# A change to a kernel

A Trainium2 kernel in raw Bass. Each change is traced through the code before it is run; then its result is given, and at the end why.

## The inputs

From the reference program:

~~~python
D_MODEL = 1024
BATCH = 1
SEQ = 1024
DEPTH = 1
DEC_BATCH = 8
DEC_SEQ = 8
PAST_LEN = 1024
PAGE_SIZE = 128
HEAD_DIM = 64
NSA_HEADS = 8
NSA_KV_HEADS = 2
NSA_GROUP = NSA_HEADS // NSA_KV_HEADS
CMP_BLOCK = 32
CMP_STRIDE = 16
CMP_HIDDEN = 2 * HEAD_DIM
SEL_BLOCK = 64
N_SELECT = 16
WINDOW = 512
FOX_HEADS = 8
N_BUCKETS = 32
MAX_DISTANCE = 128
D_FF = 2816
CONV_W = 3
PLE_DIM = 256
Q_BLOCK = 128
ALPHA = (2.0 * DEPTH) ** 0.25
BETA = (8.0 * DEPTH) ** -0.25
LN_EPS = 1e-5
NSA_Q_W = NSA_HEADS * HEAD_DIM
NSA_KV_W = NSA_KV_HEADS * HEAD_DIM
NSA_GATE_W = NSA_HEADS * 3
FOX_W = FOX_HEADS * HEAD_DIM
IN_SPLITS = (NSA_Q_W, 6 * NSA_KV_W, NSA_GATE_W, FOX_W, FOX_W, FOX_W, FOX_HEADS, D_MODEL, D_MODEL)
D_IN = sum(IN_SPLITS)
kernel_name = "hybrid_nsa_fox_decoder_step"
~~~

The reference program's inputs, by name, type and shape:

~~~text
x_prompt: float32 [1, 1024, 1024]
x_sample: float32 [8, 8, 1024]
p_prompt: float32 [1, 1, 1024, 256]
p_sample: float32 [1, 8, 8, 256]
cache_fox_kv: float32 [1, 80, 128, 2, 8, 64]
cache_fox_logf: float32 [1, 80, 128, 8]
cache_nsa_kv: float32 [1, 80, 128, 4, 2, 64]
state_nsa_win: float32 [1, 8, 512, 2, 2, 64]
state_ffn_conv: float32 [1, 8, 2, 2816]
page_table: int32 [8, 8]
w_in: float32 [1, 1024, 4896]
b_forget: float32 [1, 8]
nsa_cmp_pe: float32 [1, 2, 32, 64]
nsa_cmp_w1: float32 [1, 2, 32, 64, 128]
nsa_cmp_w2: float32 [1, 2, 128, 64]
rel_bias: float32 [32, 8]
w_branch_a: float32 [1, 512, 1024]
w_branch_b: float32 [1, 512, 1024]
w_out: float32 [1, 1024, 1024]
ln1_g: float32 [1, 1024]
ln1_b: float32 [1, 1024]
ln2_g: float32 [1, 1024]
ln2_b: float32 [1, 1024]
w_ffn_up: float32 [1, 1024, 2816]
w_ffn_gate: float32 [1, 1024, 2816]
ffn_conv_w: float32 [1, 3, 2816]
ffn_conv_b: float32 [1, 2816]
w_ffn_down: float32 [1, 2816, 1024]
w_ple: float32 [1, 256, 1024]
w_ple_gate: float32 [1, 1024, 1024]
~~~

## The kernel

This version passes the check below. Parts that the changes do not touch are left out, as marked.

~~~python
from contextlib import ExitStack
import concourse.bass as bass
from concourse import mybir
F32 = mybir.dt.float32
I32 = mybir.dt.int32
ALU = mybir.AluOpType
ACT = mybir.ActivationFunctionType
P = 128
D = 1024
KD = D // P
T = 1024
NREQ, TQ = 8, 8
# ... lines 13 to 17 left out
RP = NT * P
NTP = T // P
# ... lines 20 to 23 left out
WINDOW = 512
# ... lines 25 to 32 left out
FLOOR = 1.0e29
# ... lines 34 to 42 left out
CMP, SLC, WIN, FOX = 0, 1, 2, 3
# ... lines 44 to 68 left out
class EarlyLayout:
    def __init__(self, arena):
# ... lines 71 to 84 left out
        self.bias_slc = view(arena, 0, 2, 2, T)
        self.bias_fox, self.diag_fox, self.causal = view(arena, 4224, 2, 2, T), view(arena, 8320, 2, 4, P), view(arena, 9344, P)
        self.probs, self.probs_cmp = view(arena, 9472, 3, 2, T), view(arena, 15616, 2, 2, 64)
        self.fkT, self.fv = view(arena, 15872, 4, T), view(arena, 19968, NTP, FW)
        self.kcT, self.vc = view(arena, 24064, 64), view(arena, 24128, P, rows=64)
        self.nmax, self.sums = view(arena, 24256, 4, 2, 2), view(arena, 24272, 4, 2)
        self.bias_win = view(arena, 25088, 2, 2, WINDOW + P)
        self.keyT, self.v_slc, self.v_win = view(arena, 27648, 2, T), view(arena, 29696, NTP, P), view(arena, 30720, NTP, P)
def query_place(keep, kind, g):
    place = keep.qfT if kind == FOX else keep.qT
    return place[:, g, 0:KD * P].rearrange("p (k n) -> p k n", k=KD)
def query_weights(eng, keep, io, g):
    w_in = io["w_in"][0].rearrange("(k p) f -> p k f", p=P)
    for kvh in range(NKVH):
        c = C_NQ + kvh * NG * HD + g * HD
        eng.dma_start(query_place(keep, SLC, g)[:, :, kvh * HD:(kvh + 1) * HD], w_in[:, :, c:c + HD]).then_inc(keep.wn_in[g], 16)
    eng.dma_start(query_place(keep, FOX, g), w_in[:, :, C_FQ + g * P:C_FQ + (g + 1) * P]).then_inc(keep.wf_in[g], 16)
def slc_bias(eng, at, io, turn, there):
    for j in range(2):
        for half in range(2):
            eng.dma_start(at.bias_slc[:, half, j, :], bias_tile(io, half * NG + 2 * turn + j, False, P - T, P, T)).then_inc(there[j], 16)
# ... lines 106 to 113 left out
def project_rows(k, keep, io):
# ... lines 115 to 174 left out
    def rows_tensor(pe):
# ... lines 176 to 186 left out
        def two_pieces(i, low, high):
            t0, m = tiles[i]
            for c in range(KD):
                for n, q in ((low, 0), (high, HD)):
# ... lines 191 to 270 left out
def bias_tile(io, h, masked, first, rows, width):
    row = io["bias_rows"][h if isinstance(h, int) else bass.ds(h, 1)]
    return bass.AP(row.tensor, row.offset + (NDIST if masked else 0) + DIST0 + first, [[2 * NDIST - 1, rows], [1, width]])
def load_compressor(eng, io, cw, there):
    for kv in range(2):
        eng.dma_start(cw.w1[:, kv], io["nsa_cmp_w1"][0, kv].rearrange("(l two) d k -> (two d) l k", two=2)).then_inc(there, 16)
        eng.dma_start(cw.w2[:, kv], io["nsa_cmp_w2"][0, kv]).then_inc(there, 16)
        eng.dma_start(cw.pe[:, kv], io["nsa_cmp_pe"][0, kv].rearrange("(l two) d -> (two d) l", two=2), allow_slow_non_contiguous=True).then_inc(there, 16)
# ... lines 279 to 296 left out
def prepare_prompt(k, keep, io, rows):
# ... lines 298 to 300 left out
    with ExitStack() as local:
# ... lines 302 to 322 left out
        def _(sp):
# ... lines 324 to 333 left out
            src = io["o_nsa_kv"][0:T, 0:256].rearrange("(r q two) (c d) -> r two q c d", q=P, two=2, d=HD)
# ... lines 335 to 343 left out
            for b in range(NREQ):
                sp.dma_start(past[b * 8:(b + 1) * 8, PAST:PAST + TQ],
                             bass.AP(io["o_logf"].tensor, (T + b * TQ) * 8, [[1, 8], [8, TQ]]), allow_slow_non_contiguous=True).then_inc(new_in, 16)
# ... lines 347 to 364 left out
        def _(pe):
            rows_tensor(pe)
            def queries(g, first, kind, there, ready, saved):
                pe.wait_ge(there, 32 if kind == SLC else 16)
                if g:
                    pe.wait_ge(saved, g)
                for b, (t0, n) in enumerate(BLOCKS):
                    for c in range(KD):
                        mm = pe.matmul(ps[:, first + b, 0:n], query_place(keep, kind, g)[:, c, :], keep.xT[:, c, t0:t0 + n],
                                       start=(c == 0), stop=(c == KD - 1))
                mm.then_inc(ready, 1)
            def nsa(g):
                queries(g, 4, SLC, keep.wn_in[g], nsa_ready, nsa_saved)
            def fox(g):
                queries(g, 1, FOX, keep.wf_in[g], fox_ready, fox_saved)
# ... lines 380 to 414 left out
        def _(act):
            rows_scalar(act)
            def save(g):
                act.wait_ge(nsa_ready, g + 1)
                nc.scalar.activation(keep.qT[:, g, 0:726].rearrange("p (b n) -> p b n", b=2), ps[:, 4:6, 0:363], ACT.Copy, scale=SCALE)
                nc.scalar.activation(keep.qT[:, g, 726:R], ps[:, 6, 0:R - 726], ACT.Copy, scale=SCALE).then_inc(nsa_saved, 1)
# ... lines 421 to 423 left out
            nc.scalar.activation(ln[:], e[:], ACT.Ln, bias=1.0).then_inc(act_done, 1)
# ... lines 425 to 430 left out
            save(0)
# ... lines 432 to 438 left out
            save(1)
            save(2)
            act.wait_ge(hid_ready, 1)
            act.wait_ge(pb_saved, 1)
            for kv in range(2):
                nc.scalar.activation(cw.hid[:, kv].rearrange("p h n -> p (h n)"),
                                     ps[:, HIGH, kv * 2 * CMP_N:(kv + 1) * 2 * CMP_N], ACT.Gelu_apprx_tanh,
                                     bias=keep.cmp_bias[:, kv:kv + 1]).then_inc(hid_saved, 1)
            save(3)
        @block.vector
        def _(dve):
# ... lines 450 to 455 left out
            def save(g):
                dve.wait_ge(fox_ready, g + 1)
                nc.vector.tensor_scalar(keep.qfT[:, g, 0:726].rearrange("p (b n) -> p b n", b=2), ps[:, 1:3, 0:363], SCALE, None, ALU.mult)
                nc.vector.tensor_scalar(keep.qfT[:, g, 726:R], ps[:, 3, 0:R - 726], SCALE, None, ALU.mult).then_inc(fox_saved, 1)
# ... lines 460 to 475 left out
            nc.vector.tensor_tensor(z[:], keep.ff[:], bf[:].rearrange("p (o h) -> p o h", o=1).broadcast_to([P, NT, 8]),
                                    ALU.add).then_inc(z_done, 1)
# ... lines 478 to 482 left out
            step(nc.vector.tensor_scalar(w[:], e[:], 1.0, None, ALU.add))
# ... lines 484 to 489 left out
            save(0)
            dve.wait_ge(logfT_done, 2)
            dve.wait_ge(table_set, 2)
            nc.vector.tensor_tensor_scan(neg_c[:], one[0:8].broadcast_to([8, T]), logfT[:, 0:T], 0.0, ALU.mult,
                                         ALU.subtract).then_inc(sums_done, 1)
            dve.wait_ge(cw_in, 16 * COMPRESSOR_DMAS)
            for l in range(16):
                for kv in range(2):
# ... lines 498 to 500 left out
                    elif (l, kv) != (15, 1):
                        step(nc.vector.scalar_tensor_tensor(out=acc, in0=row, scalar=weight, in1=acc, op0=ALU.mult, op1=ALU.add))
                    else:
                        nc.vector.scalar_tensor_tensor(out=acc, in0=row, scalar=weight, in1=acc, op0=ALU.mult,
                                                       op1=ALU.add).then_inc(pe_weighted, 1)
# ... lines 506 to 508 left out
            save(1)
# ... lines 510 to 513 left out
            save(2)
# ... lines 515 to 523 left out
            nc.vector.tensor_copy(keep.vc[0:CMP_N, :], ps[0:CMP_N, HIGH, HD:HD + P]).then_inc(kcvc_saved, 1)
class Pair:
    def __init__(self, n, turn, i, branch, j):
        self.n, self.turn, self.i, self.branch, self.j = n, turn, i, branch, j
        self.g = 2 * turn + j
        done = self.done = turn * NTP + TILE_ORDER.index(i)
        self.group = 4 * done + GROUPS.index(branch)
        if branch == CMP:
            self.k0, self.width = 0, 8 * i + 7
            self.slot, self.buf, self.freed = j, done % 2, self.group - 8 + 1
        else:
            big = BIG.index(branch)
            self.k0, self.width = 0, (i + 1) * P
            if branch == WIN:
                self.k0 = max(0, i - WINDOW // P) * P
                self.width = (i + 1) * P - self.k0
            self.slot = (6 * done + 2 * big + j) % 3
            self.buf = (3 * done + big) % 2
            before = GROUPS.index(BIG[big - 2]) + 4 * (done - (big < 2))
            self.freed = before + 1
        self.tiles = [(self.k0 // P + t, s, w) for t, (s, w) in enumerate(split(self.width, P))]
        self.wide = self.width > 512
        self.chunks = split(len(self.tiles), 4)
TILE_ORDER = (6, 0, 5, 1, 4, 2, 3, 7)
FIRST_TILE, LAST_TILE = TILE_ORDER[0], TILE_ORDER[-1]
ORDER = ((CMP, 0), (SLC, 0), (SLC, 1), (WIN, 0), (CMP, 1), (WIN, 1), (FOX, 0), (FOX, 1))
# ... lines 550 to 556 stand in the diff
def turn_bank(p, c, half):
    return TURN_BANKS[(2 * (TURNED_BEFORE[p.n] + c) + half) % 3]
def pair_no(turn, i, branch, j):
    return (turn * NTP + TILE_ORDER.index(i)) * 8 + ORDER.index((branch, j))
def prompt_attention(k, keep, io):
    nc, ps, bank = k.nc, k.ps, k.bank
    with ExitStack() as local:
        at = keep.early
        bias_slc, bias_win, bias_fox, diag_fox, causal = at.bias_slc, at.bias_win, at.bias_fox, at.diag_fox, at.causal
        probs, probs_cmp, nmax, sums = at.probs, at.probs_cmp, at.nmax, at.sums
        spare = keep.xT[:].rearrange("p c n -> p (c n)")
        probsT = spare[:, 0:8 * T].rearrange("p (b t h j q) -> p b t h j q", b=2, t=NTP, h=2, j=2)
        probsT_cmp = spare[:, 8 * T:9 * T].rearrange("p (b t h j q) -> p b t h j q", b=2, t=1, h=2, j=2)
        (mask_in, win_in, fox_in, scores_ready, half_max, logits_done, exp_done, guarded, inverse_ready,
         diag_ready, normed, turned_a, turned_b, saved_a, saved_b, pv_done, nsa_saved, fox_saved) = k.sems(
            "mask_in", "win_bias_in", "fox_bias_in", "scores_ready", "half_max", "logits_done",
            "exp_done", "sum_guarded", "inverse_ready", "diag_ready", "normed", "pa_turned_a", "pa_turned_b",
            "pa_saved_a", "pa_saved_b", "pv_done", "pa_nsa_saved", "pa_fox_saved")
        slc_in = keep.slc_in
        queries_ready, queries_a, queries_b = k.sems("fox3_ready", "fox3_saved_a", "fox3_saved_b")
        query_banks = TURN_BANKS
        keep.cw_in, = k.sems("cw_in_r")
        keep.k_in = k.sems(*(f"k_pages{s}_in" for s in range(4)))
        ahead = RequestLayout(keep, keep.arena)
        win_copied, zero_set = k.sems("win_copied", "zero_set")
        (keep.raw_in, keep.neg_c_in, keep.const_in, keep.filled_in, keep.queries_ready, keep.neg_c_ready) = k.sems(
            "raw_in_r", "neg_c_in", "const_in_r", "filled_in", "queries_ready", "neg_c_ready")
        def scores_at(p, half, s=0, w=None):
            base = half * 1024 + (0 if p.wide else (p.n % 2) * 512)
            return bank[:, base + s:base + s + (p.width if w is None else w)]
        def probs_of(p, half, s=0, w=None):
            return (probs_cmp if p.branch == CMP else probs)[:, p.slot, half, s:s + (p.width if w is None else w)]
        def turned_of(p):
            return (probsT_cmp if p.branch == CMP else probsT)[:, p.buf]
        block = local.enter_context(nc.Block())
        @block.sync
        def _(sp):
            sp.dma_start(causal[:], io["c_causal"]).then_inc(mask_in, 16)
            for turn in range(2):
                if turn:
                    sp.wait_ge(logits_done, 2 * pair_no(0, LAST_TILE, CMP, 1) + 2)
                    slc_bias(sp, at, io, turn, slc_in)
                if turn:
                    sp.wait_ge(logits_done, 2 * pair_no(0, LAST_TILE, WIN, 1) + 2)
                for half in range(2):
                    for j in range(2):
                        sp.dma_start(bias_win[:, half, j, :],
                                     bias_tile(io, half * NG + 2 * turn + j, True, -WINDOW, P, WINDOW + P)).then_inc(win_in, 16)
                if turn:
                    sp.wait_ge(logits_done, 2 * pair_no(0, LAST_TILE, FOX, 1) + 2)
                for half in range(2):
                    for j in range(2):
                        row = io["neg_sums"][4 * turn + 2 * j + half:4 * turn + 2 * j + half + 1, :]
                        sp.dma_start(bias_fox[:, half, j, :], bass.AP(row.tensor, row.offset, [[0, P], [1, T]])).then_inc(fox_in, 16)
                if turn == 0:
                    sp.dma_start(io["o_win_sample"][:, 0:WINDOW - TQ, :],
                                 io["state_nsa_win"][0].rearrange("b t k h d -> b t (k h d)")[:, TQ:WINDOW, :]).then_inc(win_copied, 16)
                    sp.dma_start(io["o_win_sample"][:, WINDOW - TQ:WINDOW, :],
                                 io["o_win_rows"][T:R, :].rearrange("(b t) c -> b t c", t=TQ)).then_inc(win_copied, 16)
# ... lines 616 to 635 left out
            sp.wait_ge(logits_done, 2 * pair_no(1, LAST_TILE, CMP, 1) + 2)
            compressor_weights(sp, ahead, io, keep.cw_in)
            sp.wait_ge(logits_done, 2 * pair_no(1, LAST_TILE, WIN, 1) + 2)
            for p in range(4):
                key_pages(sp, ahead, io, keep.first_ids, 0, p, keep.k_in)
            sp.wait_ge(logits_done, 2 * NPAIR)
# ... lines 642 to 644 left out
        def _(pe):
            def scores(p):
                wait_for = p.n if p.wide or (p.n and PAIRS[p.n - 1].wide) else p.n - 1
                if wait_for > 0:
                    pe.wait_ge(logits_done, 2 * wait_for)
                pieces = split(p.width)
                for s, w in pieces:
                    cols = slice(p.k0 + s, p.k0 + s + w)
                    for half in range(2):
                        rows = slice(half * HD, (half + 1) * HD)
                        q = (keep.qfT if p.branch == FOX else keep.qT)[rows, p.g, p.i * P:(p.i + 1) * P]
                        if p.branch == FOX:
                            keys = keep.fkT[rows, p.g, cols]
                        elif p.branch == CMP:
                            keys = keep.kcT[rows, cols]
                        else:
                            keys = keep.keyT[rows, 0 if p.branch == SLC else 1, cols]
                        mm = pe.matmul(scores_at(p, half, s, w), q, keys, start=True, stop=True)
                        if s + w == p.width:
                            mm.then_inc(scores_ready, 1)
            def turn(p, c):
                t0, m = p.chunks[c]
                for half, turned, saved in ((0, turned_a, saved_b), (1, turned_b, saved_a)):
                    if c == 0:
                        pe.wait_ge(normed, 2 * p.n + half + 1)
                    if TURNED_BEFORE[p.n] + c + half >= 2:
                        pe.wait_ge(saved, TURNED_BEFORE[p.n] + c + half - 1)
                    for x, (kt, s, w) in enumerate(p.tiles[t0:t0 + m]):
                        mm = pe.transpose(ps[0:w, turn_bank(p, c, half), x * P:(x + 1) * P], probs_of(p, half, s, w), keep.ident[:])
                    mm.then_inc(turned, 1)
            def weighted_values(p, part):
                last = len(p.tiles) - 1
                cut = (last + 2) // 2
                some = list(enumerate(p.tiles))[part * cut:(part + 1) * cut]
                if p.branch != FOX and not some:
# ... lines 680 to 683 left out
                done = p.done
                if p.branch == FOX:
                    if part == 0:
                        pe.wait_ge(nsa_saved, done + 1)
                    for j in (part,):
                        for x, (kt, s, w) in enumerate(p.tiles):
                            for half in range(2):
                                h = 2 * (2 * p.turn + j) + half
# ... lines 692 to 694 left out
                else:
                    if p.branch == SLC and part == 0 and done:
                        pe.wait_ge(fox_saved, done)
                    for x, (kt, s, w) in some:
                        for half in range(2):
                            v = keep.vc[0:w, :] if p.branch == CMP else (keep.v_slc if p.branch == SLC else keep.v_win)[:, kt, :]
                            mm = pe.matmul(ps[half * HD:(half + 1) * HD, 6, 0:256], v[:, half * HD:(half + 1) * HD],
                                           turned[0:w, x, half].rearrange("p j q -> p (j q)"),
                                           start=(p.branch == SLC and x == 0), stop=(p.branch == WIN and x == last))
                if part == 1 if p.branch == FOX else some[-1][0] == last:
                    mm.then_inc(pv_done, 1)
            def values_beside(n):
                for part in (1, 0):
                    q = n - 1 - part
                    if 0 <= q < NPAIR and PAIRS[q].j == 1:
                        weighted_values(PAIRS[q], part)
            def last_queries(b):
                t0, n = BLOCKS[b]
                for c in range(KD):
                    mm = pe.matmul(ps[:, query_banks[b], 0:n], query_place(keep, FOX, NG - 1)[:, c, :], keep.xT[:, c, t0:t0 + n],
                                   start=(c == 0), stop=(c == KD - 1))
                mm.then_inc(queries_ready, 1)
            pe.wait_ge(keep.wf_in[NG - 1], 16)
            scores(PAIRS[0])
            scores(PAIRS[1])
            last_queries(0)
            scores(PAIRS[2])
            last_queries(1)
# ... lines 723 to 772 stand in the diff
                nc.vector.tensor_scalar(s, s, TINY, None, ALU.max).then_inc(guarded, 1)
                dve.wait_ge(guarded, p.n + 1)
                nc.vector.reciprocal(s, s).then_inc(inverse_ready, 1)
            def save(p, c):
                t0, m = p.chunks[c]
                w = p.tiles[t0][2]
                dve.wait_ge(turned_b, TURNED_BEFORE[p.n] + c + 1)
                if c == 0 and p.j == 0 and p.freed > 0:
                    dve.wait_ge(pv_done, p.freed)
                nc.vector.tensor_copy(turned_of(p)[0:w, t0:t0 + m, 1, p.j, :],
                                      ps[0:w, turn_bank(p, c, 1), 0:m * P].rearrange("p (t q) -> p t q", t=m)).then_inc(saved_b, 1)
            def save_queries(b):
# ... lines 785 to 804 stand in the diff
                act.wait_ge(logits_done, 2 * p.n + half + 1)
                x = probs_of(p, half)
                nc.scalar.activation(x, x, ACT.Exp, bias=nmax[:, p.n % 4, half, 0:1], scale=-1.0,
                                     accum_out=sums[:, p.n % 4, half:half + 1]).then_inc(exp_done, 1)
            def save(p, c):
                t0, m = p.chunks[c]
                w = p.tiles[t0][2]
                act.wait_ge(turned_a, TURNED_BEFORE[p.n] + c + 1)
                if c == 0 and p.j == 0 and p.freed > 0:
                    act.wait_ge(pv_done, p.freed)
                nc.scalar.copy(turned_of(p)[0:w, t0:t0 + m, 0, p.j, :],
                               ps[0:w, turn_bank(p, c, 0), 0:m * P].rearrange("p (t q) -> p t q", t=m)).then_inc(saved_a, 1)
            def save_out(p):
                heads, cols = slice(2 * p.turn, 2 * p.turn + 2), slice(p.i * P, (p.i + 1) * P)
                act.wait_ge(pv_done, p.group + 1)
                if p.branch == WIN:
# ... lines 821 to 842 stand in the diff
        @block.gpsimd
        def _(pool):
            def set_diagonal(p):
                if p.i == FIRST_TILE:
                    pool.wait_ge(fox_in, 64 * p.turn + 64)
                if p.done % NTP >= 2:
                    pool.wait_ge(logits_done, 2 * pair_no(p.turn, TILE_ORDER[p.done % NTP - 2], FOX, 1) + 2)
                nc.gpsimd.tensor_tensor(diag_fox[:, p.done % 2], bias_fox[:, :, :, p.i * P:(p.i + 1) * P].rearrange("p h j n -> p (h j) n"),
                                        causal[:].rearrange("p (o n) -> p o n", o=1).broadcast_to([P, 4, P]),
                                        ALU.add).then_inc(diag_ready, 1)
            nc.gpsimd.memset(ahead.q_nsa, 0.0).then_inc(zero_set, 1)
            nc.gpsimd.memset(ahead.same, 0.0).then_inc(zero_set, 1)
            nc.gpsimd.memset(ahead.fox_new, NEG).then_inc(zero_set, 1)
            pool.wait_ge(zero_set, 3)
            nsa_queries(nc, keep, ahead, 0, keep.queries_ready)
            pool.wait_ge(keep.queries_ready, 4)
            pool.wait_ge(mask_in, 16)
            for p in PAIRS:
                if p.branch == WIN and p.j == 0:
                    set_diagonal(p)
                pool.wait_ge(inverse_ready, p.n + 1)
                for half in range(2):
                    x = probs_of(p, half)
                    gate = 1.0 if p.branch == FOX else keep.gates[:, p.i, half * 12 + p.g * 3 + p.branch:half * 12 + p.g * 3 + p.branch + 1]
                    nc.gpsimd.tensor_scalar(x, x, sums[:, p.n % 4, half:half + 1], gate, ALU.mult, ALU.mult).then_inc(normed, 1)
            pool.wait_ge(keep.filled_in, 32)
            pool.wait_ge(keep.neg_c_in, 16)
            pool.wait_ge(normed, 2 * NPAIR)
            nc.gpsimd.tensor_tensor(ahead.neg_c[:, PAST:PAST + 64], ahead.neg_c[:, PAST:PAST + 64], ahead.fox_new[:, 56:120],
                                    ALU.add).then_inc(keep.neg_c_ready, 1)
# ... lines 873 to 883 left out
class Layout:
    def __init__(self, keep, arena):
# ... lines 886 to 911 left out
        self.sig, self.part = at(31232, 2, 2, 363), at(32684, 2, 363)
# ... lines 913 to 919 left out
        self.up = [old(1, 1026 * e, 2 + T) for e in range(2)]
# ... lines 921 to 974 left out
class Ring:
    BANKS = (0, 1, 2)
    def __init__(self):
# ... lines 978 to 980 left out
        self.done = [sum(1 for x in self.engine[:i + 1] if x == self.engine[i]) for i in range(len(self.order))]
    def bank(self, n, name):
        return self.BANKS[self.index[n, name] % 3]
class RequestLayout:
    def __init__(self, keep, arena):
        xT = keep.xT[:].rearrange("p c n -> p (c n)")
        def cut(flat):
            spot = [0]
            def at(*shape, to=None):
# ... lines 990 to 994 left out
                part = flat[:, spot[0]:spot[0] + n]
                spot[0] += n
                if len(shape) == 1:
                    return part
                names = " ".join("abcd"[:len(shape)])
                return part.rearrange(f"p ({names}) -> p {names}", **{"abcd"[j]: s for j, s in enumerate(shape[:-1])})
# ... lines 1001 to 1010 left out
        self.bias_slc, self.slc_new = at(PAST + TQ), at(P)
        self.bias_win, self.win_new = at(WINDOW + TQ), at(P)
        self.p_slc, self.p_win = at(PAST + 64), at(WINDOW + 64)
        self.pT_win, self.pT_cmp, self.pT_slc, self.o_nsa = at(5, P), at(P), at(9, P), at(P)
        self.importance, self.pick, self.block_mask = at(17), at(16), at(16)
        self.nmax, self.part, self.sums, self.coef = at(4), at(6), at(4), at(4)
# ... lines 1017 to 1029 left out
        self.winT, self.p_cmp = at(2, WINDOW), at(64)
        self.q_fox = at(2, 2, 320)
def compressor_weights(sp, at, io, there):
    for kv in range(2):
        sp.dma_start(at.w1[:, kv], io["nsa_cmp_w1"][0, kv].rearrange("(l two) d k -> (two d) l k", two=2)).then_inc(there, 16)
# ... lines 1035 to 1042 left out
def raw_page(sp, at, io, ids, n, r, p, there):
    sp.dma_start(at.raw[(p % 2) * 64:(p % 2) * 64 + 64, r, p // 2, :, :],
                 nsa_page(io, ids[n, r, p])[:, 0:384].rearrange("(q two) c -> q two c", two=2)).then_inc(there, 16)
def nsa_queries(nc, keep, at, n, there):
    for r in range(2):
        tok = slice(T + (2 * n + r) * TQ, T + (2 * n + r + 1) * TQ)
# ... lines 1049 to 1061 left out
def request_attention(k, keep, io, arena, x_back, m_there):
# ... lines 1063 to 1086 left out
    with nc.Block() as block:
        @block.sync
        def _(sp):
# ... lines 1090 to 1099 left out
            def values(n, p):
# ... lines 1101 to 1103 left out
                elif n or p >= 4:
# ... lines 1105 to 1150 left out
            for half in range(2):
                sp.wait_ge(fox_pv, 2 * N_ - 1 + half)
                part = slice(half * 4 * RP, (half + 1) * 4 * RP)
                sp.dma_start(flat[:, part], io["x_turned"][:, part]).then_inc(x_back[half], 16)
        @block.gpsimd
        def _(pool):
            def queries(n):
                for r in range(2):
                    tok = slice(T + (2 * n + r) * TQ, T + (2 * n + r + 1) * TQ)
# ... lines 1160 to 1173 left out
            for n in range(N_ + 1):
                if 0 < n < N_:
                    pool.wait_ge(neg_c_in, 16 * n + 16)
                    nc.gpsimd.tensor_tensor(at.neg_c[:, PAST:PAST + 64], at.neg_c[:, PAST:PAST + 64],
                                            at.fox_new[:, first_of(n):first_of(n) + 64], ALU.add).then_inc(neg_c_ready, 1)
                    pool.wait_ge(neg_c_ready, n + 1)
                if n == 0:
                    pool.wait_ge(fox_logits, 1)
                    for r in range(2):
                        for h in range(8):
                            rows = slice(r * 64 + h * 8, r * 64 + h * 8 + 8)
                            pool.dma_start(at.bias_slc[rows, :], bias_tile(io, h, 0, -PAST, TQ, PAST + TQ)).then_inc(bias_in, 16)
                            pool.dma_start(at.bias_win[rows, :], bias_tile(io, h, 1, -WINDOW, TQ, WINDOW + TQ)).then_inc(bias_in, 16)
                    pool.wait_ge(bias_in, 16 * BIASES)
                    for r in range(2):
                        half = slice(r * 64, (r + 1) * 64)
                        for dst, src, w in ((at.slc_new, at.bias_slc, PAST), (at.win_new, at.bias_win, WINDOW)):
                            nc.gpsimd.tensor_copy(dst[half, 56 + 8 * r:64 + 8 * r], src[half, w:w + TQ]).then_inc(set_ready, 1)
                    pool.wait_ge(set_ready, 7)
                else:
                    pool.wait_ge(picked, n)
                    nc.gpsimd.tensor_tensor(at.p_slc[:, 0:PAST].rearrange("p (j n) -> p j n", n=SEL),
                                            at.bias_slc[:, 0:PAST].rearrange("p (j n) -> p j n", n=SEL),
                                            at.block_mask.rearrange("p (j o) -> p j o", o=1).broadcast_to([P, 16, SEL]),
                                            ALU.add).then_inc(slc_biased, 1)
# ... lines 1199 to 1202 left out
        def _(pe):
            at_entry = [0]
            def enter(n, name):
# ... lines 1206 to 1208 left out
                if e >= 3:
                    pe.wait_ge(used[ring.engine[e - 3]], ring.done[e - 3])
                return ring.BANKS[e % 3]
            def consumed(n, name):
                e = ring.index[n, name]
                pe.wait_ge(used[ring.engine[e]], ring.done[e])
            def turn(b, col, rows, src):
                kk = src.shape[0]
                return pe.transpose(ps[0:rows, b, col:col + kk], src, keep.ident[0:kk, 0:kk])
            def keys(n, p):
                pe.wait_ge(k_in[p % 4], 32 * (2 * n + p // 4 + 1))
                for r in range(2):
                    b = enter(n, f"k{p}{'ab'[r]}")
                    for c in range(4):
                        mm = turn(b, c * P, P, at.pages[:, p % 4, r, c * P:(c + 1) * P])
# ... lines 1224 to 1245 left out
            def raw_turns(n, kv):
                if kv == 0:
                    pe.wait_ge(raw_in, 256 * (n + 1))
                for par in range(2):
                    for r in range(2):
                        b = enter(n, f"raw{kv}{par}{'ab'[r]}")
                        for pp in range(4):
                            mm = turn(b, pp * P, P, at.raw[:, r, pp, par, kv * P:(kv + 1) * P])
                        mm.then_inc(ring_filled, 1)
            def slc_turns(n):
                for x in range(2):
                    for r in range(2):
                        b = enter(n, f"slc{x}{'ab'[r]}")
                        for j in range(4):
                            mm = turn(b, j * P, P, at.raw[:, r, 2 * x + j // 2, j % 2, 256:384])
                        mm.then_inc(ring_filled, 1)
            def win_turns(n):
                pe.wait_ge(win_in, 32 * (n + 1))
                for r in range(2):
                    b = enter(n, f"win{'ab'[r]}")
                    for j in range(4):
                        mm = turn(b, j * P, P, at.win[:, r, j, 0:P])
                    mm.then_inc(ring_filled, 1)
            def prob_turns(n, name, probs, tiles):
                b = enter(n, name)
                for x, j in enumerate(tiles):
                    mm = turn(b, x * P, P, probs[:, j * P:(j + 1) * P])
                mm.then_inc(ring_filled, 1)
            def new_prob_turns(n, name, probs, w):
                b = enter(n, name)
                turn(b, 0, w, probs).then_inc(ring_filled, 1)
# ... lines 1277 to 1371 left out
            for n in range(N_ + 1):
# ... lines 1373 to 1417 left out
                if late:
                    pe.wait_ge(nsa_saved, n)
                    b = enter(m, "out_nsa")
                    turn(b, 0, P, at.o_nsa).then_inc(ring_filled, 1)
# ... lines 1422 to 1443 left out
        def _(act):
            def save(n, name, dst, src):
                e = ring.index[n, name]
                assert ring.engine[e] == 0
                act.wait_ge(ring_filled, e + 1)
                nc.scalar.copy(dst, src).then_inc(ring_act, 1)
            def exps(probs, w, j, done):
                nc.scalar.activation(probs[:, 0:w], probs[:, 0:w], ACT.Exp, bias=at.nmax[:, j:j + 1], scale=-1.0,
                                     accum_out=at.sums[:, j:j + 1]).then_inc(done, 1)
# ... lines 1453 to 1461 left out
            def gelu(n, kv):
                e = ring.index[n, f"hidden{kv}"]
                act.wait_ge(ring_filled, e + 1)
                nc.scalar.activation(at.hid[:, kv, :], ps[:, ring.bank(n, f"hidden{kv}"), 0:4 * CMP_N], ACT.Gelu_apprx_tanh,
                                     bias=keep.cmp_bias[:, kv:kv + 1]).then_inc(ring_act, 1)
            for n in range(N_ + 1):
                now, late, m = n < N_, n > 0, n - 1
                for p in range(NPAGE):
# ... lines 1470 to 1475 left out
                    if late and p == 1:
                        act.wait_ge(ring_dve, ring.done[ring.index[m, "win_scores"]])
# ... lines 1478 to 1505 left out
        def _(dve):
            def save(n, name, dst, src):
                e = ring.index[n, name]
                assert ring.engine[e] == 1
                dve.wait_ge(ring_filled, e + 1)
                nc.vector.tensor_copy(dst, src).then_inc(ring_dve, 1)
            def logits(dst, scores, bias, low, init, done):
                nc.vector.tensor_tensor_reduce(dst, scores, bias, -1.0, init, ALU.add, ALU.min, low).then_inc(done, 1)
# ... lines 1514 to 1544 left out
            for n in range(N_ + 1):
                now, late, m = n < N_, n > 0, n - 1
                for p in range(NPAGE):
# ... lines 1548 to 1586 left out
                    if now and p == 5:
                        dve.wait_ge(fox_scored, NPAGE * n + 4)
                        dve.wait_ge(ring_dve, ring.done[ring.index[n, "fox_new"]])
# ... lines 1590 to 1601 left out
                if late:
# ... lines 1603 to 1611 left out
                    nc.vector.scalar_tensor_tensor(out=at.o_nsa, in0=ps[:, S0, P:2 * P], scalar=at.coef[:, 2:3], in1=at.o_nsa,
                                                   op0=ALU.mult, op1=ALU.add).then_inc(nsa_step, 1)
                    dve.wait_ge(nsa_step, 2 * n)
                    nc.vector.scalar_tensor_tensor(out=at.o_nsa, in0=ps[:, S0, 2 * P:3 * P], scalar=at.coef[:, 1:2], in1=at.o_nsa,
                                                   op0=ALU.mult, op1=ALU.add).then_inc(nsa_saved, 1)
# ... lines 1617 to 1626 left out
                if now:
# ... lines 1628 to 1652 left out
                    dve.wait_ge(ring_dve, ring.done[e])
# ... lines 1654 to 1657 left out
def trunk(k, keep, io, arena, x_back, m_there):
    nc, ps, bank = k.nc, k.ps, k.bank
    x = keep.xT
    with ExitStack() as local:
# ... lines 1662 to 1759 left out
        def _(pe):
            def turn(i, src):
                t0, m = TILES[i]
                pe.wait_ge(normed2, i + 1)
                for h in range(2):
                    if i > 6:
                        pe.wait_ge(saved2, 2 * (i - 1) + h + 1)
                    for j in range(4):
                        c = 4 * h + j
                        ins = pe.transpose(ps[:, 6 + h, j * P:j * P + m], src[0:m, c * P:(c + 1) * P], keep.ident[0:m, 0:m])
                    ins.then_inc(turned2, 1)
# ... lines 1771 to 1911 left out
        def _(act):
            def deviation(i, aggregated, std_done):
                t0, m = TILES[i]
                act.wait_ge(aggregated, i + 1)
                nc.scalar.activation(rstd[0:m, i % 2:i % 2 + 1], moments[0:m, i % 2, 1:2], ACT.Sqrt, bias=eps[0:m, :]).then_inc(std_done, 1)
            def scale(i, gain, shift, turned, saved):
                t0, m = TILES[i]
                act.wait_ge(turned, 2 * i + 2)
                for c in range(KD):
                    ins = nc.scalar.activation(x[:, c, t0:t0 + m], x[:, c, t0:t0 + m], ACT.Identity,
                                               bias=shift[:, c:c + 1], scale=gain[:, c:c + 1])
                ins.then_inc(saved, 2)
            def save(i, gain, shift, turned, saved):
                t0, m = TILES[i]
                for h in range(2):
                    act.wait_ge(turned, 2 * i + h + 1)
                    for j in range(4):
                        c = 4 * h + j
                        ins = nc.scalar.activation(x[:, c, t0:t0 + m], ps[:, 6 + h, j * P:j * P + m], ACT.Identity,
                                                   bias=shift[:, c:c + 1], scale=gain[:, c:c + 1])
                    ins.then_inc(saved, 1)
# ... lines 1933 to 1947 left out
            def lift(c2, j):
# ... lines 1949 to 1955 left out
                else:
                    nc.scalar.copy(at.up[j // 3][:, 2 + t0:2 + T], src[:, 0:T - t0])
                    nc.scalar.copy(at.up_r[j // 3][:, :, 2:2 + TQ], src[:, T - t0:n].rearrange("p (b t) -> p b t", t=TQ)).then_inc(up_saved, 1)
# ... lines 1959 to 2002 left out
        def _(dve):
            def evacuate(i, slot, product, evacuated, folded):
                t0, m = TILES[i]
                for n in range(2):
# ... lines 2007 to 2012 left out
                    else:
                        ins.then_inc(folded, 1)
                        dve.wait_ge(folded, n + 1)
                        nc.vector.tensor_tensor(r, r, ps[HD:HD + m, b, :], ALU.add).then_inc(evacuated, 1)
# ... lines 2017 to 2032 left out
            with dve.Fori(0, KD // 2) as c2:
                for j in range(6):
# ... lines 2035 to 2041 left out
                    nc.vector.tensor_tensor(mergedT[:, bass.ds(2 * c2 + j // 3, 1), t0:t0 + n].rearrange("p o n -> p (o n)"),
                                            at.part[:, 0, 0:n], at.part[:, 1, 0:n], ALU.add).then_inc(merged, 1)
# ... lines 2044 to 2107 left out
            for q, (i, n) in enumerate(UNITS):
# ... lines 2109 to 2115 left out
                else:
# ... lines 2117 to 2124 left out
                    nc.vector.tensor_tensor(g, z[:, 0, :], ps[0:m, b, :], ALU.add).then_inc(gate_folded, 1)
                    nc.vector.tensor_tensor(z[:, 1, :], z[:, 1, :], ps[0:m, b + 1, :], ALU.add).then_inc(fold_step, 1)
# ... lines 2127 to 2131 left out
                nc.vector.tensor_tensor(r, r, g, ALU.add).then_inc(y_done, 1)
        @block.gpsimd
        def _(pool):
# ... lines 2135 to 2140 left out
            for dst, row in ((at.gain1, io["ln1_g"][0]), (at.shift1, io["ln1_b"][0])):
                pool.dma_start(dst, bass.AP(row.tensor, row.offset, [[0, P], [1, D]])).then_inc(ln_in, 16)
            for dst, row in ((g1, io["ln1_g"][0]), (s1, io["ln1_b"][0]), (g2, io["ln2_g"][0]), (s2, io["ln2_b"][0])):
                pool.dma_start(dst[:], row.rearrange("(k p) -> p k", p=P), allow_slow_non_contiguous=True).then_inc(ln_in, 16)
# ... lines 2145 to 2151 left out
            def tails(c2):
                for e in range(2):
# ... lines 2154 to 2156 left out
                    nc.gpsimd.tensor_copy(at.tail[e][:, 0:2], at.up[e][:, T:T + 2]).then_inc(tail_set, 1)
                    nc.gpsimd.tensor_copy(at.tail[e][:, 2:TAIL].rearrange("p (b r) -> p b r", r=2), at.up_r[e][:, :, TQ:TQ + 2]).then_inc(tail_set, 1)
            for i, (t0, m) in enumerate(TILES):
# ... lines 2160 to 2174 left out
                nc.gpsimd.tensor_tensor(f, f, at.shift1[0:m, :], ALU.add).then_inc(full_done, 1)
# ... lines 2176 to 2191 left out
            for dst, row in ((at.gain2, io["ln2_g"][0]), (at.shift2, io["ln2_b"][0])):
                pool.dma_start(dst, bass.AP(row.tensor, row.offset, [[0, P], [1, D]])).then_inc(gb2_in, 16)
            pool.wait_ge(gb2_in, 32)
            for i, (t0, m) in enumerate(TILES):
# ... lines 2196 to 2199 left out
                nc.gpsimd.tensor_tensor(r, r, at.shift2[0:m, :], ALU.add).then_inc(full_done2, 1)
# ... lines 2201 to 2296 left out
~~~

## The check

Each version is built for the chip and then run in the instruction-level simulator with its race detector on. The run must end, and the outputs must be finite and agree with the reference within bounds. A version can fail by a data race, a semaphore race, a deadlock, NaN or inf, wrong values, a read of memory that it has not written, or a refusal by the build. The simulator fills memory that was never written with NaN and refuses most reads of bytes that still belong to an earlier tile.

## Change 1, to the kernel above

~~~diff
--- before.py
+++ after.py
@@ -550,7 +550,8 @@
 GROUPS, BIG = (SLC, CMP, WIN, FOX), (SLC, WIN, FOX)
 PAIRS = [Pair((t * NTP + y) * 8 + x, t, i, br, j)
          for t in range(2) for y, i in enumerate(TILE_ORDER) for x, (br, j) in enumerate(ORDER)]
-NPAIR, AHEAD, VALUES_BEHIND = len(PAIRS), 3, 2
+NPAIR, AHEAD = len(PAIRS), 4
+TWOS = [(PAIRS[n], PAIRS[n + 1]) for n in range(0, NPAIR, 2)]
 TURNED_BEFORE = [sum(len(q.chunks) for q in PAIRS[:n]) for n in range(NPAIR + 1)]
 FOX_SPLITS = [sum(q.branch == FOX and q.i > 0 for q in PAIRS[:n]) for n in range(NPAIR + 1)]
 TURN_BANKS = (4, 5, 7)
@@ -723,50 +724,54 @@
             last_queries(2)
             pe.wait_ge(queries_a, 1)
             pe.wait_ge(queries_b, 1)
-            for p in PAIRS:
-                if p.n == 1:
-                    pe.wait_ge(queries_a, 2)
-                turn(p, 0)
-                if p.n + AHEAD < NPAIR:
-                    scores(PAIRS[p.n + AHEAD])
-                values_beside(p.n)
-                if len(p.chunks) > 1:
-                    turn(p, 1)
+            scores(PAIRS[3])
+            for two in TWOS:
+                for p in two:
+                    if p.n == 1:
+                        pe.wait_ge(queries_a, 2)
+                    for c in range(len(p.chunks)):
+                        turn(p, c)
+                first, second = two
+                if first.n + AHEAD < NPAIR:
+                    scores(PAIRS[first.n + AHEAD])
+                values_beside(first.n)
+                values_beside(second.n)
+                if second.n + AHEAD < NPAIR:
+                    scores(PAIRS[second.n + AHEAD])
             values_beside(NPAIR)
             values_beside(NPAIR + 1)
         @block.vector
         def _(dve):
-            def logits(p):
-                if p.i == FIRST_TILE:
+            def logits(p, half):
+                if half == 0 and p.i == FIRST_TILE:
                     if p.branch in (SLC, CMP):
                         dve.wait_ge(slc_in[p.j], 32 * p.turn + 32)
                     elif p.j == 0:
                         dve.wait_ge(win_in if p.branch == WIN else fox_in, 64 * p.turn + 64)
-                if p.j == 0 and p.branch == FOX:
+                if half == 0 and p.j == 0 and p.branch == FOX:
                     dve.wait_ge(diag_ready, p.done + 1)
-                for half in range(2):
-                    dve.wait_ge(scores_ready, 2 * p.n + half + 1)
-                    dst = probs_of(p, half)
-                    low = nmax[:, p.n % 4, half, 0:1]
-                    if p.branch == FOX:
-                        first = p.width - P
-                        part = nmax[:, p.n % 4, half, 1:2]
-                        if first:
-                            nc.vector.tensor_tensor_reduce(dst[:, 0:first], scores_at(p, half, 0, first), bias_fox[:, half, p.j, 0:first],
-                                                           -1.0, FLOOR, ALU.add, ALU.min, part).then_inc(half_max, 1)
-                            dve.wait_ge(half_max, 2 * FOX_SPLITS[p.n] + half + 1)
-                        nc.vector.tensor_tensor_reduce(dst[:, first:], scores_at(p, half, first, P), diag_fox[:, p.done % 2, 2 * half + p.j, :],
-                                                       -1.0, part if first else FLOOR, ALU.add, ALU.min, low).then_inc(logits_done, 1)
-                        continue
-                    if p.branch == SLC:
-                        bias = bias_slc[:, half, p.j, T - p.width:T]
-                    elif p.branch == WIN:
-                        bias = bias_win[:, half, p.j, WINDOW + P - p.width:WINDOW + P]
-                    else:
-                        first = T - P + 31 - p.i * P
-                        bias = bias_slc[:, half, p.j, first:first + 16 * (p.width - 1) + 1:16]
-                    nc.vector.tensor_tensor_reduce(dst, scores_at(p, half), bias, -1.0, FLOOR, ALU.add, ALU.min,
-                                                   low).then_inc(logits_done, 1)
+                dve.wait_ge(scores_ready, 2 * p.n + half + 1)
+                dst = probs_of(p, half)
+                low = nmax[:, p.n % 4, half, 0:1]
+                if p.branch == FOX:
+                    first = p.width - P
+                    part = nmax[:, p.n % 4, half, 1:2]
+                    if first:
+                        nc.vector.tensor_tensor_reduce(dst[:, 0:first], scores_at(p, half, 0, first), bias_fox[:, half, p.j, 0:first],
+                                                       -1.0, FLOOR, ALU.add, ALU.min, part).then_inc(half_max, 1)
+                        dve.wait_ge(half_max, 2 * FOX_SPLITS[p.n] + half + 1)
+                    nc.vector.tensor_tensor_reduce(dst[:, first:], scores_at(p, half, first, P), diag_fox[:, p.done % 2, 2 * half + p.j, :],
+                                                   -1.0, part if first else FLOOR, ALU.add, ALU.min, low).then_inc(logits_done, 1)
+                    return
+                if p.branch == SLC:
+                    bias = bias_slc[:, half, p.j, T - p.width:T]
+                elif p.branch == WIN:
+                    bias = bias_win[:, half, p.j, WINDOW + P - p.width:WINDOW + P]
+                else:
+                    first = T - P + 31 - p.i * P
+                    bias = bias_slc[:, half, p.j, first:first + 16 * (p.width - 1) + 1:16]
+                nc.vector.tensor_tensor_reduce(dst, scores_at(p, half), bias, -1.0, FLOOR, ALU.add, ALU.min,
+                                               low).then_inc(logits_done, 1)
             def invert(p):
                 dve.wait_ge(exp_done, 2 * p.n + 2)
                 s = sums[:, p.n % 4, :]
@@ -785,20 +790,31 @@
                 t0, n = BLOCKS[b]
                 dve.wait_ge(queries_ready, 3)
                 nc.vector.tensor_scalar(keep.qfT[:, NG - 1, t0:t0 + n], ps[:, query_banks[b], 0:n], SCALE, None, ALU.mult).then_inc(queries_a, 1)
-            for p in PAIRS[0:AHEAD]:
-                logits(p)
+            for p in PAIRS[0:3]:
+                logits(p, 0)
+                logits(p, 1)
             invert(PAIRS[0])
             invert(PAIRS[1])
             save_queries(0)
             save_queries(2)
-            for p in PAIRS:
-                save(p, 0)
-                if p.n + AHEAD < NPAIR:
-                    logits(PAIRS[p.n + AHEAD])
-                if len(p.chunks) > 1:
-                    save(p, 1)
-                if p.n + AHEAD - 1 < NPAIR:
-                    invert(PAIRS[p.n + AHEAD - 1])
+            for first, second in TWOS:
+                more = first.n + 3 < NPAIR
+                if more:
+                    logits(PAIRS[first.n + 3], 0)
+                save(first, 0)
+                if more:
+                    logits(PAIRS[first.n + 3], 1)
+                if len(first.chunks) > 1:
+                    save(first, 1)
+                for c in range(len(second.chunks)):
+                    save(second, c)
+                if more:
+                    invert(PAIRS[first.n + 2])
+                if first.n + 4 < NPAIR:
+                    logits(PAIRS[first.n + 4], 0)
+                    logits(PAIRS[first.n + 4], 1)
+                if more:
+                    invert(PAIRS[first.n + 3])
         @block.scalar
         def _(act):
             def exps(p, half):
@@ -821,22 +837,27 @@
                     nc.scalar.copy(keep.qT[:, heads, cols], ps[:, 6, 0:256].rearrange("p (j q) -> p j q", j=2)).then_inc(nsa_saved, 1)
                 elif p.branch == FOX:
                     nc.scalar.copy(keep.qfT[:, heads, cols], ps[:, 6, 256:512].rearrange("p (j q) -> p j q", j=2)).then_inc(fox_saved, 1)
-            for p in PAIRS[0:AHEAD]:
+            for p in PAIRS[0:3]:
                 exps(p, 0)
-                if p.n < AHEAD - 1:
-                    exps(p, 1)
+                exps(p, 1)
             act.wait_ge(queries_ready, 3)
             t0, n = BLOCKS[1]
             nc.scalar.activation(keep.qfT[:, NG - 1, t0:t0 + n], ps[:, query_banks[1], 0:n], ACT.Copy, scale=SCALE).then_inc(queries_b, 1)
-            for p in PAIRS:
-                save(p, 0)
-                if p.n + AHEAD - 1 < NPAIR:
-                    exps(PAIRS[p.n + AHEAD - 1], 1)
-                if len(p.chunks) > 1:
-                    save(p, 1)
-                if p.n + AHEAD < NPAIR:
-                    exps(PAIRS[p.n + AHEAD], 0)
-                q = PAIRS[p.n - VALUES_BEHIND] if p.n >= VALUES_BEHIND else None
+            for first, second in TWOS:
+                more = first.n + 3 < NPAIR
+                save(first, 0)
+                if more:
+                    exps(PAIRS[first.n + 3], 0)
+                if len(first.chunks) > 1:
+                    save(first, 1)
+                if more:
+                    exps(PAIRS[first.n + 3], 1)
+                for c in range(len(second.chunks)):
+                    save(second, c)
+                if first.n + 4 < NPAIR:
+                    exps(PAIRS[first.n + 4], 0)
+                    exps(PAIRS[first.n + 4], 1)
+                q = PAIRS[first.n - 1] if first.n else None
                 if q and q.j == 1 and q.branch in (WIN, FOX):
                     save_out(q)
             save_out(PAIRS[-1])
~~~

### Trace

1. The hunks, in order.
   - Constants: `AHEAD` goes 3 → 4, `VALUES_BEHIND` goes, `TWOS` is added (64 twos, since NPAIR = 2·8·8 = 128).
   - PE: `scores(PAIRS[3])` joins the prologue. Each two does all turns of f and f+1, scores f+4, values beside f and f+1, then scores f+5. PSUM banks 0–3 (scores), 4/5/7 (turns), 6 (values).
   - DVE `logits(p, half)` handles one half per call. Touches `probs`, `nmax`, `half_max`, `logits_done`.
   - DVE loop: order of logits, saves and inverts.
   - ACT: exps and saves reordered, `save_out` takes `PAIRS[first.n - 1]`.

2. Is every pair handled once and in number order, as counted waits such as `scores_ready, 2 * p.n + half + 1` need? PE scores: 0,1,2,3, then f=0: 4,5; f=60: 64,65; f=122: 126,127; f=124: 128 is refused. DVE logits: 0,1,2, then f=0: 3,4; f=2: 5,6; f=124: 127. Inverts: 0,1, then 2,3; f=124: 126,127. ACT exps: 0,1,2, then 3,4; f=124: 127. Halves stay 0 then 1. FOX waits use `2 * FOX_SPLITS[p.n] + half + 1`, the per-half order. All counts match.

3. Could a logits write hit `probs` before the previous user is transposed? Slots for x=1,2,3,5,6,7 are 0,1,2,0,1,2; 6·done is a multiple of 3, so the next tile repeats them. Previous users: 5→1, 6→2, 7→3, 9→5, 10→6, 11→7, always distance 4. CMP reuses a slot after 8. Logits f+3 need turn f−1: DVE saved all its chunks in the prior two, after `dve.wait_ge(turned_b, ...)`. Logits f+4 need turn f: both `save(first, ...)` calls precede. `turned_b` covers half 0, which PE issued earlier; the Trainium skill's TensorE page states that matmuls complete in program order, and a transpose is a matmul. Closed, with no slack at f+3.

4. Are four `nmax`/`sums` slots enough? Logits m reuse slot m%4 from m−4. A turned m−4 implies `normed`, hence Pool's read of `sums`, hence `inverse_ready` and `exp_done`. Exps m wait for `logits_done` of m, so they inherit this order. Exps f+3 half 0 wait only for half 0, but DVE issued that after turn f−1 was seen. Closed.

5. Score banks: half 0 uses 0,1 and half 1 uses 2,3. Pair 3 is WIN at i=6: k0=256, width 640, wide, so PE waits for `logits_done` 6; DVE reaches logits 2 half 1 in its prologue without needing scores 3. Scores f+4, if wide or after a wide pair, wait for 2(f+4), meaning logits f+3; scores f+5 similarly for f+4. Narrow after narrow waits for n−2, the last user of that parity bank. No PE write meets a DVE read in the same bank.

6. Does the prologue close in a ring? PE scores 3 come after `queries_a` 1 and `queries_b` 1. Those need logits 0–2, exps 0–2 and `queries_ready` 3, which PE gives before waiting. DVE needs `exp_done` 4 for `invert(PAIRS[1])`; ACT supplies it. Scores 3 are needed first in the DVE loop, after `save_queries(2)`. No ring.

7. Turn banks: use u = 2(TURNED_BEFORE+c)+half takes bank u%3 of (4,5,7). Pair 0 takes 4,5, freed by the two query waits. Pair 1 has u=2, bank 7, behind `pe.wait_ge(queries_a, 2)`. u=3 waits `saved_a` 1; u=4 waits `saved_b` 1; u=5 waits `saved_a` 2. ACT reaches its second save after exps(3,1), which needs logits(3,1), which DVE issues after save(0,0). That save needs only turn(0,0), already issued. For general f, ACT's exps(f+3,0) needs DVE's logits(f+3,0), issued before save(f,0) and fed by scores f+3 from the prior two. Closed.

8. Can a save wait on `pv_done` that PE would post only after the turns in progress? Value points: SLC1 (x=2) part 0 in two 2, part 1 in two 4; CMP1 in two 4; WIN1 (x=5) both parts in two 6; FOX1 (x=7) both parts in the next tile's two 0.
   - SLC0 save, x=1, freed = 4d−1: WIN of tile d−1, posted in the previous two 6.
   - WIN0 save, x=3, freed = 4d: FOX of d−1, posted in two 0; this save is in two 2.
   - FOX0 save, x=6, freed = 4d+1: SLC of d, posted in two 4; this save is in two 6.
   - CMP0 save, freed = 4d−6: two tiles back.
   All come from an earlier two. FOX0 also cannot overwrite a `probsT` buffer SLC is still reading, for the same wait.

9. Bank 6 and `save_out`. q=f−1 is odd, so x=5 at two 6 and x=7 at the next two 0, and the filter catches both. At two 6 ACT waits for `pv_done` 4d+3, posted by `values_beside(second.n)`. ACT first needs exps f+4, hence scores f+4, placed before the values; no ring. FOX values in the next two 0 wait `nsa_saved` done+1, given by ACT at the end of two 6. SLC values in two 2 wait `fox_saved` done, given at the end of two 0. Value order stays SLC, CMP, WIN, FOX, so the SLC `start` cannot clear an open group. The wait lines inside `weighted_values` (680–683) are left out; the saves of f do not depend on values later in the same two, so `weighted_values` of q=f has its data coming.

10. The last trip: f=126 puts out q=125 (WIN). PE then does `values_beside(128)` (127 part 0, needing `nsa_saved` 16) and `values_beside(129)`; `save_out(PAIRS[-1])` follows. ACT reaches q=125 first. Closed.

11. Pool and SP. FOX0 logits (x=6) run in two 2 as f+4 and need `diag_ready`; Pool sets it at x=3, after pair 2, inverted in two 0. In turn 1, pair 67 needs `fox_in` 128, for which SP waits `logits_done` 128, covering pair 63. Logits 64–66 do not need `fox_in`; they need `slc_in`, released after pair 60. The wait conditions guarded by `half == 0` precede both halves. SP's late loads wait on `logits_done` of 124, 125 and 127: logits 125 and 127 half 1 still follow save(n−3, 0), as before, and 124 follows more saves. No guard weakened. SP lines 616–635 are left out.

12. Operands: no new tensor or shape appears; `bias`, `first` and `part` are still set before use in each half call. `return` replaces `continue` with the same effect. Printed uses of `VALUES_BEHIND` are all removed.

13. Weighing: the riskiest access is logits(f+3, 0), issued before any save of the current two, into the slot of pair f−1. The loop `for c in range(len(second.chunks)): save(second, c)` of the prior two closes it, through `turned_b`. Cross-engine progress also closes in steps 7–9. The remaining doubt is in left-out lines. The forecast is a pass.

Verdict before the run: it passes the check (chance of passing: 90 in 100).

### Result

The version passed the check.

## Why change 1 passed

A near version deadlocked:

~~~text
DeadlockException: Deadlock detected!
simulate(): machine quiescent with 36 timeline(s) still parked — deadlock:
  core 0 I-2719: parked on SemWait { wait: SyncWait { sync_type: semaphore, id: 185, ant_name: Some("logits_done"), wait_mode: sem_ge_imm, wait_value: Some(122), wait_reg: None }, receive_overhead_ns: 0 }
  core 0 I-3189: parked on SemWait { wait: SyncWait { sync_type: semaphore, id: 193, ant_name: Some("pa_saved_a"), wait_mode: sem_ge_imm, wait_value: Some(11), wait_reg: None }, receive_overhead_ns: 29 }
[cut]
~~~

From that version to this one:

~~~diff
--- before.py
+++ after.py
@@ -859,5 +859,5 @@
                     exps(PAIRS[first.n + 4], 1)
                 q = PAIRS[first.n - 1] if first.n else None
-                if q and q.branch in (WIN, FOX):
+                if q and q.j == 1 and q.branch in (WIN, FOX):
                     save_out(q)
             save_out(PAIRS[-1])
~~~

The easiest break is the output save that ACT makes at most once per two. `q = PAIRS[first.n - 1]` is always an odd pair: x=1 SLC0, x=3 WIN0, x=5 WIN1 or x=7 FOX1. `if q and q.j == 1 and q.branch in (WIN, FOX):` keeps only the last two.

Without `q.j == 1`, at first.n=4 ACT calls `save_out(PAIRS[3])`. That pair is WIN, j=0, with group 2, so `act.wait_ge(pv_done, p.group + 1)` waits for 3. PE posts the third `pv_done` only from pair 5, in the two that starts at pair 6 and after that two's turns. At i=6 the chunk counts are 1, 2, 2, 2, 1, 2, so ten ACT saves are done after pair 5. Turning pair 6, chunk 1, half 1 waits for `saved_a` at 10+1+1−1 = 11, an eleventh save that ACT never reaches.

The message shows `pa_saved_a` parked at 11; that this is PE is likely, since no engine is named. The wait on `logits_done` at 122 fits SP's turn 1 reload, 2·60+2, a consequence only. ACT's own wait is not in the visible part.

The deciding rule comes from the code: a save may wait only for values that PE issues without needing ACT's later saves. In the passing version WIN1 and FOX1 are awaited after the saves that PE's turns need.

On a chip. No chip run of this version is shown, and a pass in the simulator leaves that open.

The trace in hindsight. The forecast was right. Step 9 decided it, together with the counts in steps 7 and 8. Step 9 lists "x=5 at two 6 and x=7 at the next two 0" but does not say that odd q also reaches x=3, WIN with j=0, which `q.j == 1` must exclude. Step 13 named the `probs` reuse as riskiest instead.

Two statements are false for tile i=0, which has one key tile. Step 8, "SLC of d, posted in two 4": there it is posted in two 2. Step 9, "posted by `values_beside(second.n)`": there `values_beside(first.n)` posts it. Both are earlier, so no ring follows.

Steps 9 and 11 rested partly on left-out lines, as did the doubt in step 13. The pass settles these in the simulator only.

To carry over. When a software pipeline is regrouped into twos, list every pair that a delayed save's index can select, and check that PE posts that save's count without needing a later save from the same engine.
